# A change to a kernel

A Trainium2 kernel in raw Bass. Each change is traced through the code before it is run; then its result is given, and at the end why.

## The inputs

From the reference program:

~~~python
D_MODEL = 1024
BATCH = 1
SEQ = 512
DEPTH = 2
EXPAND = 2
D_INNER = EXPAND * D_MODEL
HEAD_DIM = 64
ROPE_THETA = 500000.0
ROPE_DIM = HEAD_DIM // 4
BLOCK = 128
EPS = 1e-6
DA_WIDTH = D_INNER // 2
DA_VDIM = 2 * HEAD_DIM
DA_HEADS = DA_WIDTH // DA_VDIM
HG_WIDTH = D_INNER - DA_WIDTH
HG_EXPAND = 128
HG_HEADS = HG_WIDTH // HG_EXPAND
HG_CHUNK = 64
SW_HEADS = D_INNER // HEAD_DIM
SW_KV_HEADS = SW_HEADS // 8
SW_WINDOW = 128
N_EVEN = (DEPTH + 1) // 2
N_ODD = DEPTH // 2
EVEN_SIZES = (DA_WIDTH, DA_WIDTH, DA_WIDTH, DA_WIDTH,
              HG_WIDTH, HG_WIDTH, HG_WIDTH, HG_WIDTH, HG_WIDTH)
ODD_SIZES = (D_INNER, SW_KV_HEADS * HEAD_DIM, SW_KV_HEADS * HEAD_DIM, D_INNER)
EVEN_IN = sum(EVEN_SIZES)
ODD_IN = sum(ODD_SIZES)
kernel_name = "hybrid_diffattn_hgrn2_swa_encoder"
_drawn_inputs = setup_inputs
def setup_inputs(seed: int = 0) -> dict:
    key = jax.random.key(seed)
    ks = jax.random.split(key, 16)
    f32 = jnp.float32
    nrm = lambda k, shp, sc: jax.random.normal(k, shp, f32) * sc
    return {
        "x": nrm(ks[0], (BATCH, SEQ, D_MODEL), 1.0),
        "norm_even": 1.0 + nrm(ks[1], (N_EVEN, D_MODEL), 0.02),
        "w_in_even": nrm(ks[2], (N_EVEN, D_MODEL, EVEN_IN), D_MODEL ** -0.5),
        "lambda_qk": nrm(ks[3], (N_EVEN, 4, HEAD_DIM), 0.1),
        "subln_w": 1.0 + nrm(ks[4], (N_EVEN, DA_VDIM), 0.02),
        "hgrn_norm_w": 1.0 + nrm(ks[5], (N_EVEN, HG_EXPAND), 0.02),
        "hgrn_lb_logits": nrm(ks[6], (2, N_EVEN, HG_WIDTH), 0.5),
        "w_out_even": nrm(ks[7], (N_EVEN, D_INNER, D_MODEL), D_INNER ** -0.5),
        "norm_odd": 1.0 + nrm(ks[8], (N_ODD, D_MODEL), 0.02),
        "w_in_odd": nrm(ks[9], (N_ODD, D_MODEL, ODD_IN), D_MODEL ** -0.5),
        "sink_logits": nrm(ks[10], (N_ODD, SW_HEADS), 0.5),
        "w_out_odd": nrm(ks[11], (N_ODD, D_INNER, D_MODEL), D_INNER ** -0.5),
        "final_norm": 1.0 + nrm(ks[12], (D_MODEL,), 0.02),
    }
def setup_inputs(seed=0):
    import zlib
    import numpy as np
    out = dict(_drawn_inputs(seed))
    spreads = {}
    factors = {'norm_even': 3.165,
     'lambda_qk': 8.0,
     'subln_w': 8.0,
     'hgrn_norm_w': 6.455,
     'norm_odd': 8.0,
     'sink_logits': 8.0,
     'final_norm': 2.893}
    for name, (base, spread) in spreads.items():
        noise = np.random.default_rng([zlib.crc32(name.encode()), seed]).standard_normal(out[name].shape)
        drawn = base * np.exp(spread * noise) if base else spread * noise
        out[name] = __import__('jax').numpy.asarray(drawn.astype(out[name].dtype))
    for name, factor in factors.items():
        out[name] = (out[name] * factor).astype(out[name].dtype)
    return out
~~~

## The kernel

This version passes the check below. Parts that the changes do not touch are left out, as marked.

~~~python
from contextlib import ExitStack
import numpy as np
import concourse.bass as bass
from concourse import mybir
ALU = mybir.AluOpType
ACT = mybir.ActivationFunctionType
AX_X = mybir.AxisListType.X
F32 = mybir.dt.float32
F32R = mybir.dt.float32r
BF16 = mybir.dt.bfloat16
U8 = mybir.dt.uint8
P = 128
SEQ = 512
DM = 1024
KT = DM // P
DI = 2 * DM
HD = 64
ROPE = HD // 4
NC = SEQ // P
HEADS = 8
PAIRS = 16
# ... lines 22 to 25 left out
SCALE = HD ** -0.5
LAM_INIT = 0.8 - 0.6 * 1.0
EPS = 1e-6
MASKED = -1e30
# ... lines 30 to 33 left out
    def __init__(self, sem, per=0, lead=0, unit=1):
        self.sem, self.per, self.lead, self.unit = sem, per, lead, unit
    def at(self, h, n):
        return self.unit * (self.lead + self.per * h + n)
    def due(self, h, n):
        return not isinstance(self.at(h, n), int) or self.at(h, n) > 0
def chunked(ap, width=P):
    return ap.rearrange("p (c w) -> p c w", w=width)
class Bank:
    def __init__(self, nc, ctx, name, per=0, lead=0, tensor=None):
        self.t = ctx.enter_context(nc.psum_tensor(f"bank_{name}", [P, SEQ], F32)) if tensor is None else tensor
        self.full = Count(ctx.enter_context(nc.semaphore(f"{name}_full")), per, lead)
        self.free = Count(ctx.enter_context(nc.semaphore(f"{name}_free")), per, lead)
    def __getitem__(self, at):
        return self.t[at]
# ... lines 49 to 51 left out
    return pe.matmul(out, lo, moving_hi, start=False, stop=stop)
class Root:
    def __init__(self, nc, ctx, name, xT, ones, eps, squares, rstd):
        sem = lambda s: Count(ctx.enter_context(nc.semaphore(f"{name}_{s}")))
        self.squared, self.added, self.summed = map(sem, ("squared", "added", "summed"))
# ... lines 57 to 78 left out
        act.activation(self.rstd, self.rstd, ACT.Exp, scale=-0.5).then_inc(self.rooted.sem, 1)
class Unscaled:
    def __init__(self, nc, ctx, name, xT, w, hH, hL):
        sem = lambda s: Count(ctx.enter_context(nc.semaphore(f"{name}_{s}")))
        self.high, self.low = map(sem, ("high", "low"))
        self.xT, self.w, self.hH, self.hL = xT, w, hH, hL
    def split_high(self, act, k, of=None):
        of = self.xT[:, k] if of is None else of
        act.activation(self.hH[:, k], of, ACT.Copy, scale=self.w[:, k:k + 1]).then_inc(self.high.sem, 1)
    def split_low(self, dve, k, of=None):
        of = self.xT[:, k] if of is None else of
# ... lines 90 to 93 left out
class Handover:
    def __init__(self, nc, ctx, xT, wn, ones, eps, rstd):
        self.hH = ctx.enter_context(nc.sbuf_tensor("hH", [P, KT, SEQ], F32R))
        self.hL = ctx.enter_context(nc.sbuf_tensor("hL", [P, KT, SEQ], F32R))
        tensors = [ctx.enter_context(nc.psum_tensor(f"bank_proj{b}", [P, SEQ], F32)) for b in range(2)]
        self.tensors = tensors
        self.PB = [Bank(nc, ctx, "odd_proj0", 6, 2, tensors[0]), Bank(nc, ctx, "odd_proj1", 2, 3, tensors[1])]
# ... lines 101 to 113 left out
def even_layer(nc, w_raw, w_hi, w_lo, wn, rstd, xT, eye, ones, rope, eps, x, w_in, w_out, norm, lam, subln, hgw,
               rope_d, levels_d, eye_d, w_in_next, norm_next, over):
    with ExitStack() as ctx:
        sb = lambda name, shape, dt=F32: ctx.enter_context(nc.sbuf_tensor(name, shape, dt))
        sem = lambda name, *a, **k: Count(ctx.enter_context(nc.semaphore(name)), *a, **k)
# ... lines 119 to 123 left out
        qs = sb("qs", [P, 2, SEQ], F32R)
        ks = sb("ks", [P, 2, 2, SEQ], F32R)
        v = sb("v", [P, NC, P])
        probs = sb("probs", [P, 2, SEQ])
# ... lines 128 to 136 left out
        query = sb("query", [P, SEQ])
# ... lines 138 to 148 left out
        neg_max = small[:, 8:16]
        row_sum, weight = small[:, 16:24], small[:, 24:32]
# ... lines 151 to 159 left out
        PB = [Bank(nc, ctx, f"proj{b}", 3, 1, (*over.tensors, None)[b]) for b in range(3)]
        S = [Bank(nc, ctx, "score0", 10, 0), Bank(nc, ctx, "score1", 10, 0)]
        O, W = Bank(nc, ctx, "out", 6, -4), Bank(nc, ctx, "wide", 4, -3)
# ... lines 163 to 171 left out
        ready = sem("constants_ready")
# ... lines 173 to 179 left out
        opened, rope_scaled = sem("gates_opened", 3), sem("rope_scaled_even")
        summed = sem("decays_summed", 2 * NC)
# ... lines 182 to 206 left out
        def near(ap, l, first=0):
# ... lines 208 to 221 left out
        def final(h, first=HEADS - 1):
# ... lines 223 to 932 left out
            def weigh(h, t):
                b = weight[:, 2 * t + 1:2 * t + 2]
                dve.wait_ge(S[0].free.sem, S[0].free.at(h, t + 1))
                dve.wait_ge(S[1].free.sem, S[1].free.at(h, t + 1))
                if mixing.due(h, 4 * t):
                    dve.wait_ge(mixing.sem, mixing.at(h, 4 * t))
                dve.reciprocal(weight[:, 2 * t:2 * t + 2], row_sum[:, 2 * t:2 * t + 2]).then_inc(mixing.sem, 1)
                dve.wait_ge(mixing.sem, mixing.at(h, 4 * t + 1))
                dve.tensor_tensor(b, b, lam_t, ALU.mult).then_inc(mixing.sem, 1)
# ... lines 942 to 1283 left out
def odd_layer(nc, w_raw, w_hi, w_lo, rstd, xT, eye, rope, eps, w_in, w_out, norm_out, sink_d, band_d, out, over):
    with ExitStack() as ctx:
        sb = lambda name, shape, dt=F32: ctx.enter_context(nc.sbuf_tensor(name, shape, dt))
        sem = lambda name, *a, **k: Count(ctx.enter_context(nc.semaphore(name)), *a, **k)
# ... lines 1288 to 1294 left out
        parts = sb("parts2", [P, 2, SEQ], F32R)
# ... lines 1296 to 1315 stand in the diff
        neg_max = small[:, 16:32]
        row_sum, weight = small[:, 32:48], small[:, 48:64]
# ... lines 1318 to 1324 stand in the diff
        w_high, w_low = sem("odd_weights_high", 4, 3), sem("odd_weights_low", 4, 3)
# ... lines 1326 to 1357 stand in the diff
        def bank_of(h, n):
            if n == -3:
                return T[1], 0
            if n % 2 == 0:
                return PB[1], (n - 2) // 2 + 1
            if isinstance(h, int) and h == 0 and n < 0:
# ... lines 1364 to 1370 stand in the diff
            return (n + 5) % 3 if n <= 0 else (n + 2) % SLOTS
        def key_head(h, half):
            return 2 * half + h // 4
        def window(t):
            lo, hi = max(0, t - 1), min(NC - 1, t + 1)
# ... lines 1376 to 1383 stand in the diff
            def load(h, n):
                if n != 1:
                    sp.wait_ge(w_low.sem, w_low.at(h, n - SLOTS))
                sp.sem_inc(load_go.sem, 1)
# ... lines 1388 to 1461 left out
        def _(pe):
            def proj(h, n, first=0, end=KT):
# ... lines 1464 to 1472 left out
                for k in range(first, end):
                    mm = split_product(pe, bank[:], w_hi[s][:, k], w_lo[s][:, k], hH[:, k], hL[:, k],
# ... lines 1475 to 1480 stand in the diff
                    pe.wait_ge(q_moved.sem, q_moved.at(h, 4 * half))
# ... lines 1482 to 1488 stand in the diff
                    mm.then_inc(S[a].full.sem, 1)
            def turns(h, half, t):
                _, n = window(t)
                for a in range(2):
                    use = tile_use(half, t)
                    pe.wait_ge(softened[a].sem, softened[a].at(h, tile_use(half, t)))
# ... lines 1495 to 1499 left out
            def values(h, half, t, group):
                lo, n = window(t)
                if t % 2 == 0 and O.free.due(h, 2 * half + t // 2):
                    pe.wait_ge(O.free.sem, O.free.at(h, 2 * half + t // 2))
                for a in range(2):
                    pe.wait_ge(T[a].free.sem, T[a].free.at(h, tile_use(half, t)))
                at = O[:, (t % 2) * 2 * P:(t % 2 + 1) * 2 * P]
                for j in range(n):
                    value = v[:, lo + j, 2 * half + group].rearrange("p i f -> p (i f)")
                    for part in range(2):
                        mm = pe.matmul(at, value, probsT[:, part, j].rearrange("p a q -> p (a q)"),
# ... lines 1511 to 1524 stand in the diff
                pe.wait_ge(o_low.sem, o_low.at(h, 0))
# ... lines 1526 to 1537 left out
            def first_head():
# ... lines 1539 to 1564 left out
                proj(0, 3, 0, 2)
# ... lines 1566 to 1572 stand in the diff
                scores(0, 1, 2)
# ... lines 1574 to 1579 left out
            def half_step(h, half, group, group_before, last):
                n = 1 if half == 0 else 3
                before, h_before = 1 - half, (h if half else h - 1)
                turns(h_before, before, 3)
                scores(h, half, 0)
                proj(h, n, 0, 4)
                values(h_before, before, 3, group if half else group_before)
# ... lines 1587 to 1593 stand in the diff
                turns(h, half, 1)
# ... lines 1595 to 1607 left out
            def late_tile(j, bank, use):
                h = HEADS - 1
                pe.wait_ge(y_low.sem, y_low.at(h, 0))
                pe.wait_ge(o_low.sem, o_low.at(h, 0))
                pe.wait_ge(bank.free.sem, bank.free.at(h, use - 1))
                for m in range(2):
                    mm = split_product(pe, bank[:], o_hi[:, m, j * P:(j + 1) * P], o_lo[:, m, j * P:(j + 1) * P],
                                       y[:, m, 0], y[:, m, 1], m == 0, m == 1 and j < 6)
                if j < 6:
                    mm.then_inc(bank.full.sem, 1)
# ... lines 1618 to 1639 left out
            def last_values(t):
                lo, n = window(t)
                if t == 2:
                    pe.wait_ge(PB[1].free.sem, PB[1].free.at(HEADS - 1, 1))
                for a in range(2):
                    pe.wait_ge(T[a].free.sem, T[a].free.at(HEADS - 1, tile_use(1, t)))
                at = PB[1][:, pair(t - 2)]
                for j in range(n):
                    value = v[:, lo + j, 3].rearrange("p i f -> p (i f)")
                    for part in range(2):
                        mm = pe.matmul(at, value, probsT[:, part, j].rearrange("p a q -> p (a q)"),
# ... lines 1651 to 1663 stand in the diff
                for k in range(4):
                    added_bank, added_use = ADDED[t // 2, i][k // 2]
                    pe.wait_ge(added_bank.free.sem, added_bank.free.at(HEADS - 1, added_use))
                    mm = pe.transpose(bank[:, k * P:(k + 1) * P], xT[:, 4 * i + k, t * P:(t + 1) * P], eye[:])
# ... lines 1668 to 1673 left out
                iteration(h, 1, 1)
# ... lines 1675 to 1698 stand in the diff
            open_two(0, 2, (1,))
# ... lines 1700 to 1706 stand in the diff
            close_two(0, 6)
# ... lines 1708 to 1722 left out
        def _(act):
            def high(h, n):
# ... lines 1725 to 1728 left out
                    act.wait_ge(bank.full.sem, bank.full.at(h, use))
# ... lines 1730 to 1755 stand in the diff
                act.activation(swapped[0:HD, 0:2], by_head[HD:P, :, 0], ACT.Copy).then_inc(swap.sem, 1)
# ... lines 1757 to 1768 stand in the diff
                act.activation(gate[:, half], gate[:, half], ACT.Silu).then_inc(opened.sem, 1)
            def keep_values(g):
                act.wait_ge(v_turned.sem, v_turned.at(0, g + 1))
                act.activation(v[:, :, 2 * g:2 * g + 2, 0], T[0][:].rearrange("p (c e f) -> p c e f", e=2, f=HD),
                               ACT.Copy).then_inc(v_high.sem, 1)
# ... lines 1774 to 1779 left out
            def half_step(h, half, zeroth, last):
                before, h_before = 1 - half, (h if half else h - 1)
# ... lines 1782 to 1788 left out
                if half:
                    high(h, 4)
# ... lines 1791 to 1798 stand in the diff
# ... lines 1799 to 1803 left out
                if not half:
                    high(h, 3)
                    if last:
# ... lines 1807 to 1820 stand in the diff
                    half_step(h, 1, zeroth, last)
            def high_first_y():
                act.wait_ge(scaled_y.sem, scaled_y.at(HEADS - 1, 1))
                act.wait_ge(q_moved.sem, q_moved.at(HEADS - 1, 4))
                act.activation(parts[:, 0], gated[:, 0], ACT.Copy).then_inc(y_high.sem, 1)
            def swap_last():
                act.wait_ge(PB[1].full.sem, PB[1].full.at(HEADS - 1, 2))
                act.wait_ge(O.free.sem, O.free.at(HEADS - 1, 3))
# ... lines 1829 to 1846 stand in the diff
                    act.wait_ge(row_turned[p].sem, row_turned[p].at(0, n))
                    act.activation(ks[:, (2 * t + i) * SEQ:(2 * t + i + 1) * SEQ], ROWS[t, i][0][:], ACT.Square,
                                   accum_out=row_squares[:, t, i:i + 1]).then_inc(row_squared[p].sem, 1)
# ... lines 1850 to 1855 left out
            def scale_weighted(t, i, n):
# ... lines 1857 to 1859 left out
                act.activation(at, at, ACT.Copy, scale=row_rstd[:, t:t + 1]).then_inc(kept_scalar.sem, 1)
# ... lines 1861 to 1865 left out
# ... lines 1866 to 1887 stand in the diff
# ... lines 1888 to 1897 left out
        def _(dve):
            def scale_rope():
                dve.wait_ge(over.rope_landed.sem, over.rope_landed.at(0, 1))
                for i in range(2):
                    dve.tensor_tensor(rope[:, i], rope[:, i], rstd[:], ALU.mult).then_inc(rope_scaled.sem, 1)
                dve.wait_ge(rope_scaled.sem, rope_scaled.at(0, 2))
            def take_values(g):
                dve.wait_ge(PB[1].full.sem, PB[1].full.at(0, g - 2))
# ... lines 1906 to 1916 stand in the diff
# ... lines 1917 to 1927 left out
            def part(h, n):
# ... lines 1929 to 1938 left out
# ... lines 1939 to 1960 stand in the diff
                _, n = window(t)
                for a in range(2):
                    dve.wait_ge(probs_high[a].sem, probs_high[a].at(h, tile_use(half, t)))
                    dve.tensor_tensor(probsT[:, 1, 0:n, a], chunked(T[a][:, 0:n * P]),
                                      probsT[:, 0, 0:n, a].bitcast(F32), ALU.subtract).then_inc(T[a].free.sem, 1)
            def keep_values(g):
# ... lines 1967 to 1986 stand in the diff
                to = chunked(summed[:])[:, 2 * i:2 * i + 2]
                dve.tensor_tensor(to[0:HD], by_head[0:HD, :, 0], swapped[0:HD, 0:2],
# ... lines 1989 to 2002 stand in the diff
# ... lines 2003 to 2013 left out
            def low_out(h, m):
# ... lines 2015 to 2020 stand in the diff
            low(0, -2)
            rotate(0, -5)
# ... lines 2023 to 2030 stand in the diff
            take_values(1)
            low(0, 0)
# ... lines 2033 to 2039 stand in the diff
                maxima(h, half, 0)
# ... lines 2041 to 2052 stand in the diff
                    scale_gate(0, 2, 1)
                if not first:
                    add_halves(h_before, before, 1)
# ... lines 2056 to 2059 left out
                if first:
# ... lines 2061 to 2068 stand in the diff
                if not half and not first:
# ... lines 2070 to 2075 left out
                elif zeroth:
# ... lines 2077 to 2086 stand in the diff
                    maxima(h, half, 3)
                low_turn(h, half, 2)
# ... lines 2089 to 2095 stand in the diff
                    low(h, 3)
                else:
                    low(h, 6)
# ... lines 2099 to 2105 stand in the diff
                if not last:
                    half_step(h, 1, zeroth, last)
            def add_late(j, bank, use):
                dve.wait_ge(bank.full.sem, bank.full.at(HEADS - 1, use))
                dve.tensor_tensor(xT[:, j], xT[:, j], bank[:], ALU.add).then_inc(bank.free.sem, 1)
# ... lines 2111 to 2114 left out
            def add_last_halves():
                dve.wait_ge(swap.sem, swap.at(HEADS - 1, 8))
                by_head = PB[1][:].rearrange("p (t a q) -> p t a q", t=2, a=2)
                to = chunked(summed[:])[:, 2:4]
                dve.tensor_tensor(to[0:HD], by_head[0:HD, :, 0], swapped[0:HD, 0:2],
# ... lines 2120 to 2141 stand in the diff
                else:
# ... lines 2143 to 2153 stand in the diff
                                  ALU.subtract).then_inc(pair_low.sem, 1)
            def add_two(p, j):
                bank, use = TWO[p, j]
# ... lines 2157 to 2174 left out
            def keep_rows(t, i):
                cols = slice(i * SEQ, (i + 1) * SEQ)
                dve.wait_ge(row_rooted[t // 2].sem, row_rooted[t // 2].at(0, 3))
                dve.scalar_tensor_tensor(out=rows[t][:, cols], in0=ROWS[t, i][0][:], scalar=row_rstd[:, t:t + 1],
                                         in1=w_final[:, cols], op0=ALU.mult, op1=ALU.mult).then_inc(kept_vector.sem, 1)
            iteration(0, True, False)
            with dve.Fori(1, HEADS - 1) as h:
# ... lines 2182 to 2215 stand in the diff
            add_two(0, 4)
# ... lines 2217 to 2235 left out
def hybrid_encoder(nc, x, norm_even, w_in_even, lambda_qk, subln_w, hgrn_norm_w, w_out_even, norm_odd, w_in_odd,
                   sink_logits, w_out_odd, final_norm, rope_d, levels_d, eye_d, band_d, out):
    with ExitStack() as ctx:
        sb = lambda name, shape, dt=F32: ctx.enter_context(nc.sbuf_tensor(name, shape, dt))
        xT = sb("xT", [P, KT, SEQ])
        eye, ones, eps = sb("eye", [P, P]), sb("ones", [P, P]), sb("eps", [P, 1])
# ... lines 2242 to 2251 left out
def constants():
# ... lines 2253 to 2263 left out
    i = np.arange(P)
# ... lines 2265 to 2271 stand in the diff
    import concourse.bacc as bacc
    from concourse.bass_utils import run_bass_kernel_spmd as run
    x, w_in_even, w_out_even = np.asarray(x), np.asarray(w_in_even), np.asarray(w_out_even)
    assert x.shape == (1, SEQ, DM) and np.asarray(hgrn_lb_logits).shape[1] == 1
# ... lines 2276 to 2293 left out
~~~

## The check

Each version is built for the chip and then run in the instruction-level simulator with its race detector on. The run must end, and the outputs must be finite and agree with the reference within bounds. A version can fail by a data race, a semaphore race, a deadlock, NaN or inf, wrong values, a read of memory that it has not written, or a refusal by the build. The simulator fills memory that was never written with NaN and refuses most reads of bytes that still belong to an earlier tile.

## Change 1, to the kernel above

~~~diff
--- before.py
+++ after.py
@@ -1296,20 +1296,19 @@
         qs = sb("qs2", [P, 2, 2, SEQ], F32R)
         ks = sb("ks2", [P, 4 * 2 * SEQ], F32R)
         v = sb("v2", [P, NC, 4, 2, HD], F32R)
-        probs = sb("probs2", [P, 2, 2, 3 * P])
+        probs = sb("probs2", [P, 2, 2, 3 * P + 1])
         probsT = sb("probsT", [P, 2, 3, 2, P], F32R)
         summed = sb("summed", [P, SEQ])
-        spread = sb("spread", [P, 2 * NC, HD])
         gate = sb("gate2", [P, 2, SEQ])
         gated = sb("gated", [P, 2, SEQ])
         vt = sb("vt2", [P, SEQ])
         turned = sb("turned2", [P, 2, SEQ])
         soft = sb("soft2", [P, 2, SEQ])
         small = sb("small2", [P, 64])
-        sink, neg_sink = sb("sink", [P, 2 * PAIRS]), sb("neg_sink", [P, 2 * PAIRS])
+        sink, raised_sink = sb("sink", [P, 2 * PAIRS]), sb("raised_sink", [P, 2 * PAIRS])
         row_squares, row_rstd = sb("row_squares", [P, NC, 2]), sb("row_rstd", [P, NC])
-        band = sb("band", [P, 3 * P])
-        lowest = sb("lowest", [P, 2, 2])
+        band = sb("band", [P, 5 * P + 2])
+        highest = sb("highest", [P, 1])
         w_final = soft[:, :, :].rearrange("p a t -> p (a t)")
         rows = [w[:, :, :].rearrange("p k c -> p (k c)") for w in w_raw]
         swapped = vt[:].rearrange("p (t q) -> p t q", q=P)
@@ -1318,7 +1317,7 @@
         PB = over.PB
         S = [Bank(nc, ctx, f"odd_score{a}", 8) for a in range(2)]
         T = [Bank(nc, ctx, f"odd_turn{a}", 8, a) for a in range(2)]
-        O, W = Bank(nc, ctx, "odd_out", 4), Bank(nc, ctx, "odd_wide", 6, -5)
+        O, W = Bank(nc, ctx, "odd_out", 4), Bank(nc, ctx, "odd_wide", 4, -3)
         ready, landed = sem("odd_constants_ready"), sem("odd_constants_landed", unit=DMA)
         w_in_sem = over.w_landed
         load_go = sem("odd_load_go")
@@ -1326,32 +1325,30 @@
         o_in = [sem(f"odd_out_weights{m}_landed", 1, 0, unit=DMA) for m in range(2)]
         o_high, o_low = sem("odd_out_weights_high", 2), sem("odd_out_weights_low", 2)
         softened = [sem(f"odd_probs_ready{a}", 8) for a in range(2)]
-        lowered, mask_go = sem("odd_sinks_taken", 2), sem("odd_mask_go")
+        exped = [sem(f"odd_exponentials{a}", 8) for a in range(2)]
+        sink_taken, mask_go = sem("odd_sinks_taken", 4), sem("odd_mask_go")
         roped = sem("odd_roped", 10, 15)
         k_moved, q_moved = sem("odd_k_moved", unit=DMA), sem("odd_q_moved", 8, 4, unit=DMA)
         v_turned, v_kept = sem("odd_v_turned"), sem("odd_v_kept")
         rope_scaled = sem("rope_scaled")
-        sink_shift, sink_exp = sem("sink_shifted", 2), sem("sink_exp", 2)
-        weighed = sem("weighed", 4)
+        weighed = sem("rows_weighed", 8)
         probs_high = [sem(f"turned_probs_high{a}", 8) for a in range(2)]
         swap, added = sem("halves_swapped", 8), sem("halves_added", 4)
         opened = sem("gate_opened", 2)
-        spread_out = sem("weights_spread", 2)
         scaled_y, y_high, y_low = sem("odd_y_scaled", 2), sem("odd_y_high", 2), sem("odd_y_low", 2)
         v_high = sem("values_high")
-        pair_shift, pair_exp, pair_weighed = sem("pair_sink_shifted"), sem("pair_sink_exp"), sem("pair_weighed")
-        pair_spread, pair_gated = sem("pair_weights_spread"), sem("pair_gated")
+        pair_gated = sem("pair_gated")
         pair_high, pair_low = sem("pair_y_high"), sem("pair_y_low")
         row_turned, row_squared, row_rooted = ([sem(f"pair{p}_rows_{what}") for p in range(2)]
                                                for what in ("turned", "squared", "rooted"))
         row_weighted = sem("rows_weighted")
         kept_vector, kept_scalar = sem("rows_kept_vector"), sem("rows_kept_scalar")
         final_landed, stores = sem("final_norm_landed", unit=DMA), sem("stored", unit=DMA)
-        ROWS = {(0, 0): (S[0], 10), (1, 0): (S[1], 10), (0, 1): (W, 10), (1, 1): (O, 5),
+        ROWS = {(0, 0): (S[0], 10), (1, 0): (S[1], 10), (0, 1): (W, 6), (1, 1): (O, 5),
                 (2, 0): (T[0], 10), (3, 0): (PB[0], 7), (2, 1): (T[1], 10), (3, 1): (PB[1], 4)}
-        ADDED = {(0, 0): ((O, 4), (S[0], 9)), (0, 1): ((S[1], 9), (W, 9)),
+        ADDED = {(0, 0): ((O, 4), (S[0], 9)), (0, 1): ((S[1], 9), (W, 5)),
                  (1, 0): ((PB[0], 6), (T[0], 9)), (1, 1): ((T[1], 9), (PB[1], 3))}
-        TWO = {(0, 0): (O, 4), (0, 2): (S[0], 9), (0, 4): (S[1], 9), (0, 6): (W, 9),
+        TWO = {(0, 0): (O, 4), (0, 2): (S[0], 9), (0, 4): (S[1], 9), (0, 6): (W, 5),
                (1, 0): (PB[0], 6), (1, 2): (T[0], 9), (1, 4): (T[1], 9), (1, 6): (PB[1], 3)}
         pair = lambda p: slice(2 * P * p, 2 * P * (p + 1))
         w_cols = w_in.rearrange("(k p) n -> p k n", p=P)
@@ -1364,7 +1361,7 @@
                 return PB[0], -1 if n == -5 else 0
             return PB[0], 3 * ((n - 1) // 2) + 1
         def tile_bank(j):
-            return (PB[0], 3 * (j // 4) + 2 + (j % 4) // 2) if j % 2 == 0 else (W, 3 * (j // 4) + 2 + (j % 4) // 2)
+            return (PB[0], 3 * (j // 4) + 2 + (j % 4) // 2) if j % 2 == 0 else (W, 2 * (j // 4) + 1 + (j % 4) // 2)
         def through(h, n):
             return 3 if isinstance(h, int) and h == 0 and n in (1, 3) else 1
         def slot(n):
@@ -1376,8 +1373,6 @@
             return lo, hi - lo + 1
         def tile_use(half, t):
             return NC * half + t + 1
-        def turn_of(half, steady):
-            return 3 * half + 1 if steady else 6
         block = ctx.enter_context(nc.Block())
         @block.sync
         def _(sp):
@@ -1475,6 +1470,7 @@
                                        k == 0, k == KT - 1)
                 if end == KT:
                     mm.then_inc(bank.full.sem, through(h, n))
+            pe.sem_inc(W.full.sem, 1)
             def scores(h, half, t):
                 lo, n = window(t)
                 if t == 0:
@@ -1482,7 +1478,7 @@
                 for a in range(2):
                     if S[a].free.due(h, tile_use(half, t) - 1):
                         pe.wait_ge(S[a].free.sem, S[a].free.at(h, tile_use(half, t) - 1))
-                    at, query = S[a][:, 0:n * P], qs[:, half, a, t * P:(t + 1) * P]
+                    at, query = S[a][:, (3 - n) * P:3 * P], qs[:, half, a, t * P:(t + 1) * P]
                     for part in range(2):
                         keys = ks[:, bass.ds((2 * key_head(h, half) + part) * SEQ + lo * P, n * P)]
                         mm = pe.matmul(at, query, keys, start=part == 0, stop=part == 1)
@@ -1511,14 +1507,6 @@
                                        start=j == 0 and part == 0, stop=j == n - 1 and part == 1)
                 if t % 2 == 1:
                     mm.then_inc(O.full.sem, 1)
-            def turn_weight(h_before, before, use):
-                if W.free.due(h_before + before, use - 1):
-                    pe.wait_ge(W.free.sem, W.free.at(h_before + before, use - 1))
-                pe.wait_ge(spread_out.sem, spread_out.at(h_before, before + 1))
-                for t in range(NC):
-                    mm = pe.transpose(W[:, t * P:(t + 1) * P], spread[:, 2 * t:2 * t + 2].rearrange("p a f -> p (a f)"),
-                                      eye[:])
-                mm.then_inc(W.full.sem, 1)
             def out_tile(h, j):
                 bank, use = tile_bank(j)
                 pe.wait_ge(y_low.sem, y_low.at(h, 0))
@@ -1566,7 +1554,6 @@
                 values(0, 0, 3, 0)
                 turns(0, 1, 0)
                 scores(0, 1, 1)
-                turn_weight(0, 0, turn_of(1, False))
                 proj(0, 3, 2)
                 values(0, 1, 0, 0)
                 turns(0, 1, 1)
@@ -1587,7 +1574,6 @@
                 proj(h, n, 4, 8)
                 turns(h, half, 0)
                 scores(h, half, 1)
-                turn_weight(h_before, before, turn_of(half, True))
                 proj(h, n + 1, 0, 4)
                 values(h, half, 0, group)
                 proj(h, n + 1, 4, 8)
@@ -1651,13 +1637,6 @@
                                        start=j == 0 and part == 0, stop=j == n - 1 and part == 1)
                 if t == 3:
                     mm.then_inc(PB[1].full.sem, 1)
-            def turn_pair_weight(p):
-                pe.wait_ge(pair_spread.sem, pair_spread.at(0, p + 1))
-                pe.wait_ge(W.free.sem, W.free.at(HEADS - 1, 6 + p))
-                for t in (2 * p, 2 * p + 1):
-                    mm = pe.transpose(W[:, t * P:(t + 1) * P], spread[:, 2 * t:2 * t + 2].rearrange("p a f -> p (a f)"),
-                                      eye[:])
-                mm.then_inc(W.full.sem, 1)
             def turn_back(t, i):
                 bank, use = ROWS[t, i]
                 pe.wait_ge(bank.free.sem, bank.free.at(HEADS - 1, use - 1))
@@ -1675,24 +1654,22 @@
             iteration(HEADS - 1, 1, 1, last=True)
             turns(HEADS - 1, 0, 3)
             scores(HEADS - 1, 1, 0)
-            late_tile(4, W, 4)
+            late_tile(4, W, 3)
             late_tile(5, PB[0], 4)
             values(HEADS - 1, 0, 3, 1)
             turns(HEADS - 1, 1, 0)
             scores(HEADS - 1, 1, 1)
-            turn_weight(HEADS - 1, 0, 5)
             late_tile(6, PB[0], 5)
             values(HEADS - 1, 1, 0, 1)
             turns(HEADS - 1, 1, 1)
             scores(HEADS - 1, 1, 2)
-            late_tile(7, W, 6)
+            late_tile(7, W, 4)
             values(HEADS - 1, 1, 1, 1)
             add_first_part(6, PB[0])
             add_first_part(7, W)
             turns(HEADS - 1, 1, 2)
             scores(HEADS - 1, 1, 3)
             open_two(1, 0)
-            turn_pair_weight(0)
             open_two(0, 2, (0,))
             last_values(2)
             turns(HEADS - 1, 1, 3)
@@ -1700,7 +1677,6 @@
             open_two(0, 4)
             last_values(3)
             open_two(0, 0)
-            turn_pair_weight(1)
             close_two(0, 0)
             close_two(0, 2)
             close_two(0, 4)
@@ -1730,26 +1706,28 @@
                 act.activation(w_hi[s][:], w_raw[s][:], ACT.Copy).then_inc(w_high.sem, 1)
             def high_out(h, m):
                 act.wait_ge(o_in[m].sem, o_in[m].at(h, 1))
-                act.wait_ge(W.full.sem, W.full.at(h, 6))
+                act.wait_ge(W.full.sem, W.full.at(h, 4))
                 act.activation(o_hi[:, m], o_raw[:, m], ACT.Copy).then_inc(o_high.sem, 1)
             def soft_max(h, half, t):
                 _, n = window(t)
                 for a in range(2):
                     i = 8 * half + 2 * t + a
-                    at = probs[:, t % 2, a, 0:n * P]
+                    at = probs[:, t % 2, a, 0:n * P + 1]
                     act.wait_ge(S[a].free.sem, S[a].free.at(h, tile_use(half, t)))
                     act.activation(at, at, ACT.Exp, bias=neg_max[:, i:i + 1], scale=-1.0,
-                                   accum_out=row_sum[:, i:i + 1]).then_inc(softened[a].sem, 1)
+                                   accum_out=row_sum[:, i:i + 1]).then_inc(exped[a].sem, 1)
+            def divide(h, half, t):
+                _, n = window(t)
+                act.wait_ge(weighed.sem, weighed.at(h, tile_use(half, t)))
+                for a in range(2):
+                    i, at = 8 * half + 2 * t + a, probs[:, t % 2, a, 0:n * P]
+                    act.activation(at, at, ACT.Copy, scale=weight[:, i:i + 1]).then_inc(softened[a].sem, 1)
             def high_turn(h, half, t):
                 _, n = window(t)
                 for a in range(2):
                     act.wait_ge(T[a].full.sem, T[a].full.at(h, tile_use(half, t)))
                     act.activation(probsT[:, 0, 0:n, a], chunked(T[a][:, 0:n * P]),
                                    ACT.Copy).then_inc(probs_high[a].sem, 1)
-            def spread_weight(h, half):
-                act.wait_ge(weighed.sem, weighed.at(h, 2 * half + 2))
-                act.activation(spread[:], weight[:, 8 * half:8 * half + 8].unsqueeze(2).broadcast_to([P, 2 * NC, HD]),
-                               ACT.Copy).then_inc(spread_out.sem, 1)
             def swap_halves(h, half, i):
                 act.wait_ge(O.full.sem, O.full.at(h, 2 * half + i + 1))
                 by_head = O[:].rearrange("p (t a q) -> p t a q", t=2, a=2)
@@ -1757,12 +1735,8 @@
                 act.activation(swapped[HD:P, 0:2], by_head[0:HD, :, 1], ACT.Copy).then_inc(swap.sem, 1)
             def high_y(h, half):
                 act.wait_ge(scaled_y.sem, scaled_y.at(h, half + 1))
-                act.wait_ge(W.full.sem, W.full.at(h, 6))
+                act.wait_ge(W.full.sem, W.full.at(h, 4))
                 act.activation(y[:, half, 0], gated[:, half], ACT.Copy).then_inc(y_high.sem, 1)
-            def exp_sink(h, half):
-                act.wait_ge(sink_shift.sem, sink_shift.at(h, half + 1))
-                at = weight[:, 8 * half:8 * half + 8]
-                act.activation(at, at, ACT.Exp).then_inc(sink_exp.sem, 1)
             def silu(h, n, half):
                 bank, use = bank_of(h, n)
                 act.wait_ge(bank.free.sem, bank.free.at(h, use))
@@ -1791,8 +1765,9 @@
                     high(h, 5)
                 soft_max(h, half, 0)
                 if not first:
-                    spread_weight(h_before, before)
                     swap_halves(h_before, before, 1)
+                divide(h, half, 0)
+                if not first:
                     if zeroth:
                         silu(0, 1, 0)
                     silu(h_before, 4 - 2 * half, half)
@@ -1807,14 +1782,16 @@
                         high(h, 4)
                 else:
                     high(h, 6)
+                divide(h, half, 1)
                 if outs:
                     high_y(h - 1, 1)
                 high_turn(h, half, 1)
                 soft_max(h, half, 2)
                 swap_halves(h, half, 0)
+                divide(h, half, 2)
                 high_turn(h, half, 2)
                 soft_max(h, half, 3)
-                exp_sink(h, half)
+                divide(h, half, 3)
             def iteration(h, zeroth, last):
                 half_step(h, 0, zeroth, last)
                 if not last:
@@ -1829,18 +1806,9 @@
                 by_head = PB[1][:].rearrange("p (t a q) -> p t a q", t=2, a=2)
                 act.activation(swapped[0:HD, 0:2], by_head[HD:P, :, 0], ACT.Copy).then_inc(swap.sem, 1)
                 act.activation(swapped[HD:P, 0:2], by_head[0:HD, :, 1], ACT.Copy).then_inc(swap.sem, 1)
-            def exp_pair_sink(p):
-                act.wait_ge(pair_shift.sem, pair_shift.at(0, p + 1))
-                at = weight[:, 8 + 4 * p:12 + 4 * p]
-                act.activation(at, at, ACT.Exp).then_inc(pair_exp.sem, 1)
-            def spread_pair(p):
-                act.wait_ge(pair_weighed.sem, pair_weighed.at(0, 2 * p + 2))
-                act.wait_ge(W.full.sem, W.full.at(HEADS - 1, 5))
-                of = weight[:, 8 + 4 * p:12 + 4 * p].unsqueeze(2).broadcast_to([P, NC, HD])
-                act.activation(spread[:, 4 * p:4 * p + 4], of, ACT.Copy).then_inc(pair_spread.sem, 1)
             def high_pair(p):
-                act.wait_ge(W.free.sem, W.free.at(HEADS - 1, 7 + p))
-                act.wait_ge(W.full.sem, W.full.at(HEADS - 1, 6))
+                act.wait_ge(pair_gated.sem, pair_gated.at(0, p + 1))
+                act.wait_ge(W.full.sem, W.full.at(HEADS - 1, 4))
                 act.activation(y[:, 1, 0, pair(p)], gated[:, 1, pair(p)], ACT.Copy).then_inc(pair_high.sem, 1)
             def square_rows(p, ats):
                 for n, (t, i) in ats:
@@ -1866,22 +1834,21 @@
             act.preload_act_table_set(EXP_LOG)
             high_turn(HEADS - 1, 0, 3)
             soft_max(HEADS - 1, 1, 0)
-            spread_weight(HEADS - 1, 0)
             swap_halves(HEADS - 1, 0, 1)
+            divide(HEADS - 1, 1, 0)
             high_turn(HEADS - 1, 1, 0)
             soft_max(HEADS - 1, 1, 1)
-            exp_pair_sink(0)
+            divide(HEADS - 1, 1, 1)
             high_first_y()
             high_turn(HEADS - 1, 1, 1)
             soft_max(HEADS - 1, 1, 2)
             swap_halves(HEADS - 1, 1, 0)
+            divide(HEADS - 1, 1, 2)
             high_turn(HEADS - 1, 1, 2)
-            spread_pair(0)
             soft_max(HEADS - 1, 1, 3)
+            divide(HEADS - 1, 1, 3)
             high_turn(HEADS - 1, 1, 3)
-            exp_pair_sink(1)
             high_pair(0)
-            spread_pair(1)
             swap_last()
             high_pair(1)
             square_rows(0, ((1, (0, 0)), (2, (1, 0)), (3, (0, 1)), (4, (1, 1))))
@@ -1906,11 +1873,9 @@
                 if v_turned.due(0, g):
                     dve.wait_ge(v_turned.sem, v_turned.at(0, g))
                 dve.tensor_tensor(vt[:], PB[1][:], rstd[:], ALU.mult).then_inc(PB[1].free.sem, 1)
-            def scale_gate(h, n, half, weight_use=None):
+            def scale_gate(h, n, half):
                 bank, use = bank_of(h, n)
                 dve.wait_ge(bank.full.sem, bank.full.at(h, use))
-                if weight_use is not None:
-                    dve.wait_ge(W.free.sem, W.free.at(h, weight_use))
                 dve.tensor_tensor(gate[:, half], bank[:], rstd[:], ALU.mult).then_inc(bank.free.sem, through(h, n))
             ROTATED = {-5: -15, -3: -10, -1: -5, 0: 0, 1: 0, 3: 5}
             def rotate(h, n):
@@ -1939,22 +1904,24 @@
                 dve.tensor_tensor(parts[:, 1], turned[:, 0], parts[:, 0].bitcast(F32),
                                   ALU.subtract).then_inc(roped.sem, 1)
             def take_sinks(h, half):
-                if S[1].free.due(h, 4 * half - 4):
-                    dve.wait_ge(S[1].free.sem, S[1].free.at(h, 4 * half - 4))
-                dve.tensor_copy(lowest[:, half], neg_sink[:, bass.ds(2 * KT * half + 2 * h, 2)]).then_inc(lowered.sem, 1)
+                for a in range(2):
+                    if S[a].free.due(h, 4 * half):
+                        dve.wait_ge(S[a].free.sem, S[a].free.at(h, 4 * half))
+                    dve.tensor_copy(S[a][:, 3 * P:3 * P + 1],
+                                    raised_sink[:, bass.ds(2 * KT * half + 2 * h + a, 1)]).then_inc(sink_taken.sem, 1)
             def maxima(h, half, t):
                 lo, n = window(t)
-                i, at = 8 * half + 2 * t, (lo - t + 1) * P
+                i, at = 8 * half + 2 * t, {0: P, NC - 1: 3 * P + 1}.get(t, 0)
                 if t == 0:
                     take_sinks(h, half)
-                    dve.wait_ge(lowered.sem, lowered.at(h, half + 1))
+                    dve.wait_ge(sink_taken.sem, sink_taken.at(h, 2 * half + 2))
                 for a in range(2):
                     dve.wait_ge(S[a].full.sem, S[a].full.at(h, tile_use(half, t)))
                     if T[a].full.due(h, tile_use(half, t) - 2):
                         dve.wait_ge(T[a].full.sem, T[a].full.at(h, tile_use(half, t) - 2))
                     dve.sem_inc(mask_go.sem, 1)
-                    dve.tensor_tensor_reduce(out=probs[:, t % 2, a, 0:n * P], in0=S[a][:, 0:n * P],
-                                             in1=band[:, at:at + n * P], scale=-SCALE, scalar=lowest[:, half, a:a + 1],
+                    dve.tensor_tensor_reduce(out=probs[:, t % 2, a, 0:n * P + 1], in0=S[a][:, (3 - n) * P:3 * P + 1],
+                                             in1=band[:, at:at + n * P + 1], scale=-SCALE, scalar=highest[:],
                                              op0=ALU.add, op1=ALU.min,
                                              accum_out=neg_max[:, i + a:i + a + 1]).then_inc(S[a].free.sem, 1)
             def low_turn(h, half, t):
@@ -1967,20 +1934,11 @@
                 dve.wait_ge(v_high.sem, v_high.at(0, g + 1))
                 dve.tensor_tensor(v[:, :, 2 * g:2 * g + 2, 1], T[0][:].rearrange("p (c e f) -> p c e f", e=2, f=HD),
                                   v[:, :, 2 * g:2 * g + 2, 0].bitcast(F32), ALU.subtract).then_inc(v_kept.sem, 1)
-            def shift_sink(h, half):
+            def weigh(h, half, t):
+                i = 8 * half + 2 * t
                 for a in range(2):
-                    dve.wait_ge(S[a].free.sem, S[a].free.at(h, tile_use(half, NC - 1)))
-                sinks = sink[:, bass.ds(2 * KT * half + 2 * h, 2)].unsqueeze(1).broadcast_to([P, NC, 2])
-                by_tile = lambda ap: ap[:, 8 * half:8 * half + 8].rearrange("p (t a) -> p t a", a=2)
-                dve.tensor_tensor(by_tile(weight), by_tile(neg_max), sinks, ALU.add).then_inc(sink_shift.sem, 1)
-            def weigh(h, half):
-                at = slice(8 * half, 8 * half + 8)
-                dve.wait_ge(sink_exp.sem, sink_exp.at(h, half + 1))
-                for a in range(2):
-                    dve.wait_ge(softened[a].sem, softened[a].at(h, tile_use(half, NC - 1)))
-                dve.tensor_tensor(weight[:, at], weight[:, at], row_sum[:, at], ALU.add).then_inc(weighed.sem, 1)
-                dve.wait_ge(weighed.sem, weighed.at(h, 2 * half + 1))
-                dve.reciprocal(weight[:, at], weight[:, at]).then_inc(weighed.sem, 1)
+                    dve.wait_ge(exped[a].sem, exped[a].at(h, tile_use(half, t)))
+                dve.reciprocal(weight[:, i:i + 2], row_sum[:, i:i + 2]).then_inc(weighed.sem, 1)
             def add_halves(h, half, i):
                 dve.wait_ge(swap.sem, swap.at(h, 4 * half + 2 * i + 2))
                 by_head = O[:].rearrange("p (t a q) -> p t a q", t=2, a=2)
@@ -1989,14 +1947,11 @@
                                   ALU.add).then_inc(added.sem, 1)
                 dve.tensor_tensor(to[HD:P], by_head[HD:P, :, 1], swapped[HD:P, 0:2],
                                   ALU.add).then_inc(O.free.sem, 1)
-            def apply_weight(h, before, use):
-                dve.wait_ge(W.full.sem, W.full.at(h, use))
-                dve.tensor_tensor(gated[:, before], W[:], gate[:, before], ALU.mult).then_inc(W.free.sem, 1)
-            def scale_y(h_before, before, h, use):
-                dve.wait_ge(W.free.sem, W.free.at(h, use))
+            def scale_y(h_before, before, h):
+                dve.wait_ge(opened.sem, opened.at(h, before ^ 1))
                 dve.wait_ge(added.sem, added.at(h_before, 2 * before + 2))
                 dve.wait_ge(O.free.sem, O.free.at(h_before, 2 * before + 2))
-                dve.tensor_tensor(gated[:, before], gated[:, before], summed[:], ALU.mult).then_inc(scaled_y.sem, 1)
+                dve.tensor_tensor(gated[:, before], gate[:, before], summed[:], ALU.mult).then_inc(scaled_y.sem, 1)
             def low_y(h, half):
                 dve.wait_ge(y_high.sem, y_high.at(h, half + 1))
                 dve.tensor_tensor(y[:, half, 1], gated[:, half], y[:, half, 0].bitcast(F32),
@@ -2015,6 +1970,7 @@
                 dve.wait_ge(o_high.sem, o_high.at(h, m + 1))
                 dve.tensor_tensor(o_lo[:, m], o_raw[:, m], o_hi[:, m].bitcast(F32),
                                   ALU.subtract).then_inc(o_low.sem, 1)
+            dve.sem_inc(W.free.sem, 1)
             dve.wait_ge(over.rms.rooted.sem, over.rms.rooted.at(0, 1))
             take_values(0)
             scale_rope()
@@ -2023,8 +1979,9 @@
             part(0, -5)
             low(0, -1)
             dve.wait_ge(landed.sem, landed.at(0, 2))
-            dve.tensor_scalar(neg_sink[:], sink[:], -1.0, None, ALU.mult).then_inc(ready.sem, 1)
-            dve.wait_ge(ready.sem, ready.at(0, 1))
+            dve.tensor_scalar(raised_sink[:], sink[:], 1.0 / SCALE, None, ALU.mult).then_inc(ready.sem, 1)
+            dve.memset(highest[:], -MASKED).then_inc(ready.sem, 1)
+            dve.wait_ge(ready.sem, ready.at(0, 2))
             rotate(0, -3)
             keep_values(0)
             part(0, -3)
@@ -2033,7 +1990,7 @@
             low(0, 1)
             def half_step(h, half, zeroth, last):
                 before, h_before = 1 - half, (h if half else h - 1)
-                first, use = zeroth and not half, turn_of(half, not zeroth)
+                first = zeroth and not half
                 out = lambda j: zeroth or add_out(h, 4 * half + j)
                 if not first:
                     low_turn(h_before, before, 3)
@@ -2041,12 +1998,12 @@
                 if first:
                     keep_values(1)
                     rotate(0, -1)
-                if not first:
-                    weigh(h_before, before)
                 if half:
                     low(h, 4)
                 elif not first:
                     low_out(h - 1, 0)
+                weigh(h, half, 0)
+                if not half and not first:
                     low_out(h - 1, 1)
                     low_y(h - 1, 0)
                 if zeroth and half:
@@ -2061,8 +2018,8 @@
                     part(0, -1)
                     rotate(0, 0)
                 else:
-                    apply_weight(h, before, use)
-                    scale_y(h_before, before, h, use)
+                    scale_y(h_before, before, h)
+                weigh(h, half, 1)
                 if not zeroth:
                     rotate(h, 2 * half + 1)
                     part(h, 2 * half + 1)
@@ -2077,10 +2034,11 @@
                     rotate(0, 3)
                     part(0, 3)
                 out(0)
+                weigh(h, half, 2)
                 if last:
                     low(h, 3)
                 if not zeroth:
-                    scale_gate(h, 2 * half + 2, 1 - half, use)
+                    scale_gate(h, 2 * half + 2, 1 - half)
                 add_halves(h, half, 0)
                 out(1)
                 if zeroth:
@@ -2089,7 +2047,7 @@
                 if not zeroth:
                     maxima(h, half, 3)
                 out(2)
-                shift_sink(h, half)
+                weigh(h, half, 3)
                 if last:
                     low(h, 4)
                 elif not half:
@@ -2099,7 +2057,7 @@
                 if first:
                     scale_gate(0, 1, 0)
                 elif zeroth:
-                    scale_gate(h, 4, 0, use)
+                    scale_gate(h, 4, 0)
                 out(3)
             def iteration(h, zeroth, last):
                 half_step(h, 0, zeroth, last)
@@ -2120,22 +2078,8 @@
                                   ALU.add).then_inc(added.sem, 1)
                 dve.tensor_tensor(to[HD:P], by_head[HD:P, :, 1], swapped[HD:P, 0:2],
                                   ALU.add).then_inc(PB[1].free.sem, 1)
-            def shift_pair_sink(p):
-                for a in range(2):
-                    dve.wait_ge(S[a].free.sem, S[a].free.at(HEADS - 1, tile_use(1, 2 * p + 1)))
-                sinks = sink[:, 2 * KT + 2 * (HEADS - 1):2 * KT + 2 * HEADS].unsqueeze(1).broadcast_to([P, 2, 2])
-                by_tile = lambda ap: ap[:, 8 + 4 * p:12 + 4 * p].rearrange("p (t a) -> p t a", a=2)
-                dve.tensor_tensor(by_tile(weight), by_tile(neg_max), sinks, ALU.add).then_inc(pair_shift.sem, 1)
-            def weigh_pair(p):
-                at = slice(8 + 4 * p, 12 + 4 * p)
-                dve.wait_ge(pair_exp.sem, pair_exp.at(0, p + 1))
-                for a in range(2):
-                    dve.wait_ge(softened[a].sem, softened[a].at(HEADS - 1, tile_use(1, 2 * p + 1)))
-                dve.tensor_tensor(weight[:, at], weight[:, at], row_sum[:, at], ALU.add).then_inc(pair_weighed.sem, 1)
-                dve.wait_ge(pair_weighed.sem, pair_weighed.at(0, 2 * p + 1))
-                dve.reciprocal(weight[:, at], weight[:, at]).then_inc(pair_weighed.sem, 1)
             def gate_pair(p):
-                dve.wait_ge(PB[1].free.sem, PB[1].free.at(HEADS - 1, 1))
+                dve.wait_ge(opened.sem, opened.at(HEADS - 1, 2))
                 dve.wait_ge(added.sem, added.at(HEADS - 1, 2 + p + 1))
                 if p:
                     dve.wait_ge(PB[1].free.sem, PB[1].free.at(HEADS - 1, 2))
@@ -2143,11 +2087,6 @@
                     dve.wait_ge(O.free.sem, O.free.at(HEADS - 1, 3))
                 dve.tensor_tensor(gated[:, 1, pair(p)], gate[:, 1, pair(p)], summed[:, pair(p)],
                                   ALU.mult).then_inc(pair_gated.sem, 1)
-            def weight_pair(p):
-                dve.wait_ge(W.full.sem, W.full.at(HEADS - 1, 7 + p))
-                dve.wait_ge(pair_gated.sem, pair_gated.at(0, p + 1))
-                dve.tensor_tensor(gated[:, 1, pair(p)], gated[:, 1, pair(p)], W[:, pair(p)],
-                                  ALU.mult).then_inc(W.free.sem, 1)
             def low_pair(p):
                 dve.wait_ge(pair_high.sem, pair_high.at(0, p + 1))
                 dve.tensor_tensor(y[:, 1, 1, pair(p)], gated[:, 1, pair(p)], y[:, 1, 0, pair(p)].bitcast(F32),
@@ -2182,34 +2121,30 @@
                 iteration(h, False, False)
             iteration(HEADS - 1, False, True)
             maxima(HEADS - 1, 1, 0)
-            weigh(HEADS - 1, 0)
             low_turn(HEADS - 1, 0, 3)
-            add_late(4, W, 4)
+            weigh(HEADS - 1, 1, 0)
+            add_late(4, W, 3)
             add_late(5, PB[0], 4)
             add_halves(HEADS - 1, 0, 1)
             low_turn(HEADS - 1, 1, 0)
             maxima(HEADS - 1, 1, 1)
-            shift_pair_sink(0)
-            apply_weight(HEADS - 1, 0, 5)
-            scale_y(HEADS - 1, 0, HEADS - 1, 5)
+            scale_y(HEADS - 1, 0, HEADS - 1)
+            weigh(HEADS - 1, 1, 1)
             low_first_y()
             low_turn(HEADS - 1, 1, 1)
             maxima(HEADS - 1, 1, 2)
-            weigh_pair(0)
             add_late(6, PB[0], 5)
-            add_late(7, W, 6)
+            weigh(HEADS - 1, 1, 2)
+            add_late(7, W, 4)
             maxima(HEADS - 1, 1, 3)
-            shift_pair_sink(1)
             low_turn(HEADS - 1, 1, 2)
+            weigh(HEADS - 1, 1, 3)
             add_halves(HEADS - 1, 1, 0)
             gate_pair(0)
             low_turn(HEADS - 1, 1, 3)
-            weight_pair(0)
-            weigh_pair(1)
             low_pair(0)
             add_last_halves()
             gate_pair(1)
-            weight_pair(1)
             add_two(0, 0)
             low_pair(1)
             add_two(0, 2)
@@ -2265,7 +2200,8 @@
     levels = np.stack([(i[:, None] >> l + 1 == i[None, :] >> l + 1) & (i[:, None] >> l != i[None, :] >> l)
                        for l in range(LEVELS)], 1).astype(f32)
     q, k = i[:, None], i[None, :]
-    band = np.concatenate([np.where(k >= q, 0.0, MASKED), 0.0 * (q + k), np.where(k <= q, 0.0, MASKED)], 1).astype(f32)
+    left, none, right = np.where(k >= q, 0.0, MASKED), 0.0 * (q + k), np.where(k <= q, 0.0, MASKED)
+    band = np.concatenate([left, none, right, none[:, :1], left, none, none[:, :1]], 1).astype(f32)
     return {"rope": rope, "levels": levels, "eye": np.eye(P, dtype=f32), "band": band}
 def kernel(x, norm_even, w_in_even, lambda_qk, subln_w, hgrn_norm_w, hgrn_lb_logits, w_out_even, norm_odd, w_in_odd,
            sink_logits, w_out_odd, final_norm):
~~~

### Trace

1. The hunks, in order.
- Allocations: `probs2` gets 3P+1 columns. `spread`, `neg_sink` and `lowest` go; `raised_sink` and `highest` [P,1] come. `band` becomes 5P+2 columns.
- `W` goes from (6,-5) to (4,-3). Semaphores `exped`, `sink_taken` (4) and `weighed` (8) replace the sink, spread and pair ones.
- `ROWS`, `ADDED`, `TWO` and `tile_bank` take new W uses; `turn_of` goes.
- PE: one `sem_inc(W.full)`, scores right-aligned at `(3 - n) * P:3 * P`, weight transposes removed.
- ACT: exp over n*P+1 columns, new `divide`, spreads and sink exps removed.
- DVE: sinks copied into `S[a][:, 3P]`, new `maxima` operands, per-tile `weigh`, `scale_y` from `gate`, one `sem_inc(W.free)`.
- Tail: late W uses 3 and 4, pair weights removed. Constants: new band layout.

2. Space. `spread` gave 8*64*4 = 2048 bytes per partition. `probs` adds 16 bytes and `band` (2P+2)*4 = 1032. The total falls.

3. Arithmetic of the sink column. The band is left 0..127, none 128..255, right 256..383, zero 384, left 385..512, none 513..640, zero 641. Tile 0 has at = 128 and width 257: none, right, zero. Tiles 1 and 2 have at = 0 and width 385. Tile 3 has at = 385 and width 257, ending at 642 = 5P+2. Column 384 of S holds sink/SCALE, and scaling by -SCALE gives -sink. Min starting at 1e30 exceeds the masked 1.25e29. The exponential with scale -1 and bias `neg_max` gives exp(sink - max), summed into `row_sum`. The reciprocal is then the whole softmax weight. Values close.

4. Does the sink column survive tiles 0 to 3? The matmuls write columns 128..383 or 0..383 only. The Trainium skill's PSUM page says a first matmul clears bits over the bank, not data. Column 384 keeps its value, and it is fp32, so the write is legal.

5. W counts. Odd tiles 1, 3, 5, 7 have uses 1, 2, 3, 4. `at(0,4)` = -3+4 = 1, supplied by the initial increments; `at(1,0)` = 1 is the same count. For head 7, late tile 4 uses 3 (waits free 2) and late tile 7 uses 4. `TWO[0,6]` is use 5, and `ROWS[0,1]` is use 6 waiting on free 5. The chain closes, as do the `high_out` and `high_y` waits on `at(h, 4)`.

6. The probs chain. `soft_max` increments `exped`, `weigh` waits for both `exped[a]`, and `divide` waits for `weighed.at(h, tile_use)`, one increment per tile, 8 per head. `divide` then increments `softened`, for which `turns` waits. `maxima` waits for `T[a].full` of two tiles earlier before rewriting the buffer. The sink column was read by the exponential, which precedes that turn. Closed.

7. Does `scale_y` have its gate? `opened` has two per head. In the zeroth head's second half ACT runs `silu(0, 1, 0)` and then the half-1 gate. After that gate 0 of head h is count 2h+1 and gate 1 is 2h+2. `scale_y` with before 0 waits `at(h,1)` = 2h+1; with before 1 it waits `at(h,0)` = 2h, the previous head's gate 1. `gate_pair` waits `at(7,2)` = 16. These fit.

8. `scale_gate` lost its wait on W. Its write of `gate[:, 1-half]` follows the read in `scale_y`. Between them stand `rotate` and `part`, whose waits are partly left out, and `weigh(h, half, 2)`. In the first half `weigh` waits for exponentials issued on ACT after `high_y(h - 1, 1)`, which waited for `scaled_y`. In the second half ACT's `divide(h, half, 1)`, ahead of exponential 2, waits for `weigh(h, half, 1)`, which DVE issued after `scale_y`, and `weigh(h, half, 2)` waits for that exponential. No fault is shown.

9. Is there a cycle in the tail? ACT runs exp 2, swap 0, divide 2. The swap needs PE `values(...1...)`, which stands before `turns(...2)`. Those values need `low_turn` 1, which DVE issues before `maxima` 2 and `weigh` 2. DVE's `maxima` 3 needs scores 3, after turns 2, after divide 2, after `weigh` 2, which DVE has issued already. `weigh` 1 precedes `low_first_y`, matching divide 1 before `high_first_y`. `weigh` 3 precedes `add_halves(…1, 0)`, and ACT's swap came earlier. No cycle. In `half_step`, the position of `high_out` on ACT is left out.

10. New constants. `raised_sink` and `highest` each increment `ready`, and DVE waits for 2 before the first `maxima`. `sink_taken.at(h, 2 * half + 2)` covers both one-column copies, four per head. Closed.

11. `take_sinks` now writes PSUM. What orders it with tile 0's scores? DVE:
`dve.wait_ge(S[a].free.sem, S[a].free.at(h, 4 * half))`, then `dve.tensor_copy(S[a][:, 3 * P:3 * P + 1], ...)`. PE, in `scores(h, half, 0)`: wait `S[a].free.at(h, tile_use(half, 0) - 1)`, and tile_use - 1 = 4*half. Both engines are released by the same value. For h = 1, half = 0 that is 8 on each side; for h = 1, half = 1 it is 12; for h = 7, half = 1 it is 60. For h = 0, half = 0 `due` is false on both sides and neither waits.

12. Does another wait order them? PE also waits for `q_moved`, which depends on rotations DVE issued before `take_sinks`, not on the copy. Nothing on PE waits for `sink_taken`; only DVE does. DVE waits for `S[a].full` only after both copies. In the steady loop DVE passes `low_turn(h_before, before, 3)` first, so turn 3 is finished; PE issues the scores right after that turn, so they may still be running. In the tail, `maxima(HEADS - 1, 1, 0)` stands ahead of `low_turn(HEADS - 1, 0, 3)`, so even that delay is gone.

13. Do disjoint columns save it? The matmul writes 128..383 of `S[a]` and the copy 384, in one 2 KiB bank over all four quadrants. The Trainium skill's PSUM page says that a TensorE write and a VectorE write on the same bank and quadrant at once raise a collision even at disjoint columns, and that the colliding VectorE write is mostly dropped. Its rule is to guard by bank and quadrant. In the old code the sinks went to SBUF `lowest`, so this pair is new. Tiles 1 to 3 are safe, because PE waits for the free count from DVE's own read.

14. Weighing. Values, counts, W uses and tail order hold where printed. The one unordered pair is the sink copy against tile 0's score matmuls in `S[0]` and `S[1]`, in every half step from head 0 on. Nothing else ranks with it. Whether the detector reports it by order or only on overlap in time leaves some doubt. The forecast is a PSUM bank conflict, reported as a data race.

Verdict before the run: it fails with a data race (chance of passing: 36 in 100).

### Result

The version failed with a data race.

~~~text
PsumBankConflict: PSUM bank conflict (core 0): PE WRITE(bank_odd_score0) and the earlier DVE WRITE(bank_odd_score0) both use PSUM bank 2, partitions 0-31, and nothing orders them: the earlier instruction is DVE instruction #1122 and engine PE is only synchronized with DVE instructions through #1120.
Prior Instruction I-7159 : DVE TensorCopy out=[dt.float32@bank_odd_score0_set+384:[[512, 128], [1, 1]]] in=[dt.float32@raised_sink_set:[[32, 128], [1, 1]]]  update:S[odd_sinks_taken]++1
Current Instruction I-4566 :  PE Matmult wait:S[odd_q_moved]>=64 out=[dt.float32@bank_odd_score0_set+128:[[512, 128], [1, 256]]] in=[dt.float32r@ks2_set:[[4096, 128], [1, 256]], dt.float32r@qs2_set:[[2048, 128], [1, 128]]] start_tensor_calc=True stop_tensor_calc=False tile_size=(128, 128) tile_position=(0, 0) 
~~~

## Trying a fix

Steps 11 to 13 found it: DVE #1122 copies `raised_sink` to column 384 of `bank_odd_score0`; PE's matmul writes 128..383 in bank 2 with only `q_moved`>=64, synchronized through #1120. PE must wait for `sink_taken`, and each copy moves behind the preceding reads so that wait cannot deadlock.

~~~diff
--- before.py
+++ after.py
@@ -1476,4 +1476,5 @@
                 if t == 0:
                     pe.wait_ge(q_moved.sem, q_moved.at(h, 4 * half))
+                    pe.wait_ge(sink_taken.sem, sink_taken.at(h, 2 * half + 2))
                 for a in range(2):
                     if S[a].free.due(h, tile_use(half, t) - 1):
@@ -1914,5 +1915,4 @@
                 i, at = 8 * half + 2 * t, {0: P, NC - 1: 3 * P + 1}.get(t, 0)
                 if t == 0:
-                    take_sinks(h, half)
                     dve.wait_ge(sink_taken.sem, sink_taken.at(h, 2 * half + 2))
                 for a in range(2):
@@ -1925,4 +1925,6 @@
                                              op0=ALU.add, op1=ALU.min,
                                              accum_out=neg_max[:, i + a:i + a + 1]).then_inc(S[a].free.sem, 1)
+                if t == NC - 1 and not (isinstance(h, int) and h == HEADS - 1 and half):
+                    take_sinks(h + half, 1 - half)
             def low_turn(h, half, t):
                 _, n = window(t)
@@ -1983,4 +1985,5 @@
             dve.memset(highest[:], -MASKED).then_inc(ready.sem, 1)
             dve.wait_ge(ready.sem, ready.at(0, 2))
+            take_sinks(0, 0)
             rotate(0, -3)
             keep_values(0)
~~~

PE now waits for both sink copies before tile 0's matmuls, in every half step and both banks. Each later copy directly follows the `maxima` that PE already awaited through `S[a].free`; the first precedes `rotate(0, -3)`, so no new cycle should appear. Counts stay four per head, with no copy after the last half. Remaining risks are the expression `h + half`, left-out lines at the layer boundary, and a second fault hidden behind this early one. Chance of passing: 76 in 100.

The patched version passed the check.

The pass confirms the order for both score banks; the patched version was not run on a chip. It cures the fault. PE now waits for both copies before it writes either bank, so the `S[1]` copy no longer overlaps tile 0's matmul in `S[0]`, which is slightly more order than the banks need. Nothing of the change is lost. No run tested the moved copies apart from the new wait, so their need is not proven.

## Why change 1 failed

The deciding rule is the guard by bank × quadrant, from the Trainium skill's PSUM page. Before the change the sinks went to SBUF `lowest`, and VectorE touched a score bank only to read it, after `S[a].full`, while PE's next write waited for `S[a].free`. On a chip an overlap can raise `PSUM_COLLISION`, and a mostly dropped VectorE write would leave a stale sink.

The trace in hindsight. The forecast was right. Steps 11 to 13 decided it: equal free counts on both sides, no wait on the copy, one shared bank. Step 11 already had the failing instance, "neither waits" at head 0, half 0. Step 8 rested on left-out lines for the second half, and step 9 left the place of `high_out` open. The patched version keeps it, so its pass speaks for it in the simulator. The doubt in step 14 is settled: the message objects that "nothing orders them", without naming an overlap in time. Step 13 left out that the disjoint-column write pair was measured on one host only.

To carry over. When a value that lived in SBUF is moved into a spare column of a PSUM bank that TensorE writes, check that, in every bank and quadrant that both touch, the copy and each matmul are ordered: one must wait, directly or through other waits, until the other has finished. Disjoint columns, or both engines waiting for the same earlier free count, do not order the two writes.
